# A change to a kernel

A Trainium2 kernel in Tile. Each change is traced through the code before it is run; then its result is given, and at the end why.

## The inputs

From the reference program:

~~~python
D_MODEL = 1024
BATCH = 1
SEQ = 1024
DEPTH = 2
HEAD_DIM = 64
N_GROUPS = 4
GROUP_WIDTH = D_MODEL // N_GROUPS
N_GROUP_HEADS = GROUP_WIDTH // HEAD_DIM
N_IN_SLICES = 13
D_IN = N_IN_SLICES * GROUP_WIDTH
D_FF = 4 * D_MODEL
CONV_WIDTH = 4
RG_LRU_C = 8.0
RET_CHUNK = 128
HGRN_CHUNK = 64
SB_BLOCK = 128
ROPE_BASE = 10000.0
LN_EPS = 1e-5
NORM_EPS = 1e-6
GATE_FLOOR = 1e-30
DEEPNORM_ALPHA = (2 * DEPTH) ** 0.25
DEEPNORM_BETA = (8 * DEPTH) ** -0.25
kernel_name = "hybrid_rglru_retention_stickbreak_hgrn2"
_drawn_inputs = setup_inputs
def setup_inputs(seed: int = 0) -> dict:
    key = jax.random.key(seed)
    ks = jax.random.split(key, 24)
    f32 = jnp.float32
    nrm = lambda k, shape, s: jax.random.normal(k, shape, f32) * s
    lam_u = jax.random.uniform(ks[10], (DEPTH, GROUP_WIDTH), f32, minval=0.9, maxval=0.999)
    lam_p = lam_u ** (1.0 / RG_LRU_C)
    return {
        "x": jax.random.normal(ks[0], (BATCH, SEQ, D_MODEL), f32),
        "ln_in_g": 1.0 + nrm(ks[1], (D_MODEL,), 0.02),
        "ln_in_b": nrm(ks[2], (D_MODEL,), 0.02),
        "w_in": nrm(ks[3], (DEPTH, D_MODEL, D_IN), D_MODEL ** -0.5),
        "conv_w": nrm(ks[4], (DEPTH, CONV_WIDTH, GROUP_WIDTH), CONV_WIDTH ** -0.5),
        "conv_b": nrm(ks[5], (DEPTH, GROUP_WIDTH), 0.02),
        "rg_wa": nrm(ks[6], (DEPTH, N_GROUP_HEADS, HEAD_DIM, HEAD_DIM), HEAD_DIM ** -0.5),
        "rg_ba": nrm(ks[7], (DEPTH, N_GROUP_HEADS, HEAD_DIM), 0.1),
        "rg_wx": nrm(ks[8], (DEPTH, N_GROUP_HEADS, HEAD_DIM, HEAD_DIM), HEAD_DIM ** -0.5),
        "rg_bx": nrm(ks[9], (DEPTH, N_GROUP_HEADS, HEAD_DIM), 0.1),
        "rg_lambda": jnp.log(lam_p) - jnp.log1p(-lam_p),
        "ret_norm_g": 1.0 + nrm(ks[11], (DEPTH, GROUP_WIDTH), 0.02),
        "hgrn_lb_logits": nrm(ks[12], (DEPTH, GROUP_WIDTH), 0.5),
        "hgrn_norm_g": 1.0 + nrm(ks[13], (DEPTH, GROUP_WIDTH), 0.02),
        "w_out": nrm(ks[14], (DEPTH, D_MODEL, D_MODEL), D_MODEL ** -0.5 * DEEPNORM_BETA),
        "ln1_g": 1.0 + nrm(ks[15], (DEPTH, D_MODEL), 0.02),
        "ln1_b": nrm(ks[16], (DEPTH, D_MODEL), 0.02),
        "w_up": nrm(ks[17], (DEPTH, D_MODEL, D_FF), D_MODEL ** -0.5),
        "w_down": nrm(ks[18], (DEPTH, D_FF, D_MODEL), D_FF ** -0.5 * DEEPNORM_BETA),
        "ln2_g": 1.0 + nrm(ks[19], (DEPTH, D_MODEL), 0.02),
        "ln2_b": nrm(ks[20], (DEPTH, D_MODEL), 0.02),
    }
def setup_inputs(seed=0):
    import zlib
    import numpy as np
    out = dict(_drawn_inputs(seed))
    spreads = {}
    factors = {'conv_b': 3.026, 'rg_ba': 8.0, 'rg_bx': 8.0, 'ret_norm_g': 8.0, 'hgrn_norm_g': 8.0}
    for name, (base, spread) in spreads.items():
        noise = np.random.default_rng([zlib.crc32(name.encode()), seed]).standard_normal(out[name].shape)
        drawn = base * np.exp(spread * noise) if base else spread * noise
        out[name] = __import__('jax').numpy.asarray(drawn.astype(out[name].dtype))
    for name, factor in factors.items():
        out[name] = (out[name] * factor).astype(out[name].dtype)
    return out
~~~

## The kernel

This version passes the check below. Parts that the changes do not touch are left out, as marked.

~~~python
from contextlib import ExitStack, nullcontext
import numpy as np
import concourse.bass as bass
import concourse.tile as tile
from concourse import mybir
from concourse._compat import with_exitstack
F32 = mybir.dt.float32
F32R = mybir.dt.float32r
BF16 = mybir.dt.bfloat16
U8 = mybir.dt.uint8
I32 = mybir.dt.int32
AF = mybir.ActivationFunctionType
ALU = mybir.AluOpType
AX = mybir.AxisListType
P = 128
S = 1024
DM = 1024
DEPTH = 2
KT = DM // P
NT = S // P
GW = 256
NH = 4
DH = 64
DFF = 4096
LN_EPS = 1e-5
NORM_EPS = 1e-6
GATE_FLOOR = 1e-30
ALPHA = (2 * DEPTH) ** 0.25
LEVELS = (1, 2, 4, 8, 16, 32)
NRAW, NW, NM, NZ = 2, 4, 13, 13
NPG, NPS, NPT, NPO = 3, 2, 2, 1
(A_X, A_G, R_Q, R_K, R_V, R_G, S_Q, S_K, S_V, D_Q, D_F, D_V, D_G) = range(13)
R_CW, R_CB, R_BA, R_BX, R_LAM, R_RG, R_HG, R_LB, N_ROWS = 0, 16, 20, 24, 28, 32, 36, 40, 44
@with_exitstack
def trunk_kernel(ctx, tc, x, ln_in_g, ln_in_b, w_in, conv_w, conv_b, rg_wa, rg_ba, rg_wx, rg_bx, rg_lambda,
# ... lines 36 to 38 left out
    V, A, T = nc.vector, nc.scalar, nc.tensor
    cpool = ctx.enter_context(tc.tile_pool(name="const", bufs=1))
    big = ctx.enter_context(tc.tile_pool(name="big", bufs=1))
    mid = ctx.enter_context(tc.tile_pool(name="mid", bufs=1))
    sm = ctx.enter_context(tc.tile_pool(name="small", bufs=8))
    pg = ctx.enter_context(tc.tile_pool(name="pg", bufs=NPG, space=bass.MemoryType.PSUM))
    pm = ctx.enter_context(tc.tile_pool(name="pm", bufs=1, space=bass.MemoryType.PSUM))
    dpool = ctx.enter_context(tc.tile_pool(name="spill", bufs=1, space=bass.MemoryType.DRAM))
    AHEAD = 3
    FIRST = ((0, 1), (1, 2), (2, 4), (4, 6), (6, 8))
    PROD = lambda s, n: t_m(s, n)
    def t_act(dt, shape, nm):
        return big.tile(shape, dt, tag="act", name=nm, bufs=8)
    def t_raw(nm):
        return big.tile([P, 1024], F32, tag="wraw", name=nm, bufs=NRAW)
    def t_w(nm):
        return big.tile([P, 1024], F32R, tag="w", name=nm, bufs=2 * NW)
    def t_z(shape, nm, dt=F32):
        return big.tile(shape, dt, tag="z", name=nm, bufs=NZ)
    def t_u(dt, shape, nm):
        return big.tile(shape, dt, tag="u", name=nm, bufs=4)
    def t_m(shape, nm):
        return mid.tile(shape, F32, tag="m", name=nm, bufs=NM)
    def t_s(shape, nm):
        return sm.tile(shape, F32, tag="s", name=nm, bufs=10)
    def p_g():
        return pg.tile([P, 512], F32, tag="g", name="pg")
    def p_s():
        return pm.tile([P, 512], F32, tag="s", name="ps", bufs=NPS)
    def p_t():
        return pm.tile([P, 512], F32, tag="t", name="pt", bufs=NPT)
    def p_o():
        return pm.tile([P, 512], F32, tag="o", name="po", bufs=NPO)
    def weave(*gens):
        gens = list(gens)
        while gens:
            gens = [g for g in gens if next(g, g) is not g]
    def boost():
        return tc.high_priority()
    K = {}
    K["eps"] = cpool.tile([P, 1], F32, name="eps")
    V.memset(K["eps"], LN_EPS)
    A.activation(t_s([P, 1], "warm"), K["eps"], AF.Sqrt)
    def bcast_rows(vec):
        t = t_z([P, DM], "lnp")
        nc.sync.dma_start(out=t, in_=vec.rearrange("(o d) -> o d", o=1).to_broadcast([P, DM]))
        return t
    def rsqrt_small(var, scale, eps, n, nm):
        ve = t_s([P, n], nm + "ve")
        V.tensor_scalar(out=ve, in0=var, scalar1=scale, scalar2=eps, op0=ALU.mult, op1=ALU.add)
        r, t = t_s([P, n], nm + "r"), t_s([P, n], nm + "t")
        V.tensor_scalar(out=r.bitcast(I32), in0=ve.bitcast(I32), scalar1=1, scalar2=None, op0=ALU.logical_shift_right)
        V.tensor_scalar(out=r.bitcast(I32), in0=r.bitcast(I32), scalar1=-1.0, scalar2=float(0x5F3759DF),
                        op0=ALU.mult, op1=ALU.add)
        for _ in range(3):
            V.tensor_tensor(out=t, in0=r, in1=r, op=ALU.mult)
            V.scalar_tensor_tensor(out=t, in0=t, scalar=-0.5, in1=ve, op0=ALU.mult, op1=ALU.mult)
            V.scalar_tensor_tensor(out=r, in0=t, scalar=1.5, in1=r, op0=ALU.add, op1=ALU.mult)
        return r
    def ln_stats(zs):
        n = len(zs)
        st, mv = t_s([P, n, 2, 6], "lnst"), t_s([P, n, 2], "lnmv")
        for i, z in enumerate(zs):
            for j in range(2):
                V.bn_stats(out=st[:, i, j, :], in_=z[:, 512 * j:512 * j + 512])
# ... lines 104 to 106 left out
        A.activation(r, var, AF.Sqrt, bias=K["eps"])
        V.tensor_scalar(out=ve, in0=var, scalar1=LN_EPS, scalar2=-0.5, op0=ALU.add, op1=ALU.mult)
        V.reciprocal(out=r, in_=r)
        V.tensor_tensor(out=t, in0=r, in1=r, op=ALU.mult)
        V.tensor_tensor(out=t, in0=t, in1=ve, op=ALU.mult)
        V.scalar_tensor_tensor(out=r, in0=t, scalar=1.5, in1=r, op0=ALU.add, op1=ALU.mult)
        return mv[:, :, 0], r
    def ln_unit(zs):
        mean, r = ln_stats(zs)
        for i, z in enumerate(zs):
            V.tensor_scalar(out=z, in0=z, scalar1=mean[:, i:i + 1], scalar2=r[:, i:i + 1], op0=ALU.subtract,
                            op1=ALU.mult)
    def ln_full(z, gb, bb, dst, last, eng):
        mean, r = ln_stats([z])
        if last:
            for i in range(2):
                c = slice(512 * i, 512 * i + 512)
                V.scalar_tensor_tensor(out=z[:, c], in0=z[:, c], scalar=mean, in1=gb[:, c], op0=ALU.subtract,
                                       op1=ALU.mult)
                V.scalar_tensor_tensor(out=z[:, c], in0=z[:, c], scalar=r, in1=bb[:, c], op0=ALU.mult, op1=ALU.add)
                nc.sync.dma_start(out=dst[:, c], in_=z[:, c])
        else:
            nb = t_s([P, 1], "lnnb")
            V.scalar_tensor_tensor(out=nb, in0=mean, scalar=-1.0, in1=r, op0=ALU.mult, op1=ALU.mult)
            A.activation(z, z, AF.Identity, scale=r, bias=nb)
            eng.tensor_tensor(out=z, in0=z, in1=gb, op=ALU.mult)
            nc.gpsimd.tensor_tensor(out=z, in0=z, in1=bb, op=ALU.add)
            nc.sync.dma_start(out=dst, in_=z)
    class Act:
        def __init__(self, nm):
            self.hi = [[None] * 2 for _ in range(2)]
            self.lo = [[None] * 2 for _ in range(2)]
            self.nm = nm
        def alloc(self, half, g):
            if self.hi[half][g] is None:
                self.hi[half][g] = t_act(F32R, [P, 4, 512], f"{self.nm}h{half}{g}")
                self.lo[half][g] = t_act(F32R, [P, 4, 512], f"{self.nm}l{half}{g}")
            return self.hi[half][g], self.lo[half][g]
        def get(self, which, kt, half):
            return (self.hi if which == 0 else self.lo)[half][kt // 4][:, kt % 4, :]
    def to_act(act, zs, nt, gcol, bcol):
        half, o, n = nt // 4, (nt % 4) * P, len(zs)
        kn = 4 // n
        for g in range(KT // kn):
            pt = p_t().rearrange("p (k c) -> p k c", k=kn)
            h32 = t_m([P, kn, n * P], "h32")
            for j in range(kn):
                k = kn * g + j
                for i in range(n):
                    T.transpose(pt[:, j, i * P:(i + 1) * P], zs[i][:, k * P:(k + 1) * P], ident)
                if n == 1 and j % 2:
                    V.tensor_scalar(out=h32[:, j, :], in0=pt[:, j, :], scalar1=gcol[:, k:k + 1],
                                    scalar2=bcol[:, k:k + 1], op0=ALU.mult, op1=ALU.add)
                else:
                    A.activation(h32[:, j, :], pt[:, j, :], AF.Identity, scale=gcol[:, k:k + 1], bias=bcol[:, k:k + 1])
            k0 = kn * g
            hi, lo = act.alloc(half, k0 // 4)
            hs, ls = [t[:, k0 % 4:k0 % 4 + kn, o:o + n * P] for t in (hi, lo)]
            A.activation(hs, h32, AF.Copy)
            V.tensor_tensor(out=ls, in0=h32, in1=hs.bitcast(F32), op=ALU.subtract)
    def split_w(raw, nm):
        hi, lo = t_w(nm + "h"), t_w(nm + "l")
        with boost():
            A.activation(hi, raw, AF.Copy)
            V.tensor_tensor(out=lo, in0=raw, in1=hi.bitcast(F32), op=ALU.subtract)
        return hi, lo
    def load_cols(w, cols, nm):
        parts = []
        for g in range(2):
            raw = t_raw(nm)
            rv = raw.rearrange("p (k c) -> p k c", k=4)
            o = 0
            for c0, n in cols:
                nc.sync.dma_start(out=rv[:, :, o:o + n],
                                  in_=w[512 * g:512 * g + 512, c0:c0 + n].rearrange("(k p) c -> p k c", p=P))
                o += n
            hi, lo = [t.rearrange("p (k c) -> p k c", k=4) for t in split_w(raw, nm)]
            parts += [(hi[:, k, :], lo[:, k, :]) for k in range(4)]
        return parts
    def load_rows(w, r0, nm):
        raw = t_raw(nm)
        nc.sync.dma_start(out=raw, in_=w[r0:r0 + P, :])
        return split_w(raw, nm)
    def mm3(ps, pairs):
        n = len(pairs)
        for i, ((ah, al), (bh, bl)) in enumerate(pairs):
            T.matmul(ps, ah, bh, start=(i == 0), stop=False)
            T.matmul(ps, ah, bl, start=False, stop=False)
            T.matmul(ps, al, bh, start=False, stop=(i == n - 1))
    def mm3_on(ps, pairs, first):
        n = len(pairs)
        for i, ((ah, al), (bh, bl)) in enumerate(pairs):
            for j, (a, b) in enumerate(((ah, bh), (ah, bl), (al, bh))):
                T.matmul(ps, a, b, start=(first and i == 0 and j == 0), stop=(i == n - 1 and j == 2),
                         skip_group_check=not first)
    def gemm_cm(w, mt, act, half):
        ps = p_g()
        c = slice(mt * P, mt * P + P)
        mm3(ps, [((w[k][0][:, c], w[k][1][:, c]), (act.get(0, k, half), act.get(1, k, half))) for k in range(KT)])
        return ps
    def gemm_tm(ps, w, act, nt):
        half, t = nt // 4, slice((nt % 4) * P, (nt % 4) * P + P)
        mm3(ps, [((act.get(0, k, half)[:, t], act.get(1, k, half)[:, t]), w[k])
                 for k in range(KT)])
    def gemm_tm_pair(w, act, pr):
        ps = p_g().rearrange("p (t c) -> p t c", t=2)
        for i in range(2):
            gemm_tm(ps[:, i, :], w, act, 2 * pr + i)
        return ps
    def rows_to_cols(col, rows):
        n = rows.shape[0]
        pt = p_t()
        T.transpose(pt[:, :n], rows, ident[:n, :n])
        A.activation(col, pt[:, :n], AF.Copy)
    def load_ln_params(nm, g, b, eng):
        g, b = [ap.rearrange("(r p) -> r p", p=P) if len(ap.shape) == 1 else ap.rearrange("l (k p) -> (l k) p", p=P)
                for ap in (g, b)]
        n = g.shape[0]
        rows = t_m([2 * n, P], "lnrow")
        for i, ap in enumerate((g, b)):
            eng.dma_start(out=rows[n * i:n * i + n, :], in_=ap)
        col = cpool.tile([P, 2 * n], F32, name=nm)
        rows_to_cols(col, rows)
        return col[:, :n], col[:, n:]
    def load_params():
        rows = t_m([N_ROWS, P], "prow")
        for r0, ap in ((R_CW, conv_w.rearrange("l w (k p) -> (l w k) p", p=P)),
                       (R_CB, conv_b.rearrange("l (k p) -> (l k) p", p=P)),
                       (R_BA, rg_ba.rearrange("l (k h) j -> (l k) (h j)", h=2)),
                       (R_BX, rg_bx.rearrange("l (k h) j -> (l k) (h j)", h=2)),
                       (R_LAM, rg_lambda.rearrange("l (k p) -> (l k) p", p=P)),
                       (R_RG, ret_norm_g.rearrange("l (k p) -> (l k) p", p=P)),
# ... lines 239 to 241 left out
        col = cpool.tile([P, N_ROWS], F32, name="pcol")
        rows_to_cols(col, rows)
        lam = col[:, R_LAM:R_LAM + 4]
        cf = cpool.tile([P, 2, 4], F32, name="cf")
        e = t_s([P, 4], "e")
        A.activation(e, lam, AF.Abs)
        A.activation(e, e, AF.Exp, scale=-1.0)
        V.tensor_scalar(out=e, in0=e, scalar1=1.0, scalar2=None, op0=ALU.add)
        A.activation(e, e, AF.Ln)
        V.scalar_tensor_tensor(out=e, in0=lam, scalar=0.0, in1=e, op0=ALU.min, op1=ALU.subtract)
        V.tensor_scalar(out=cf[:, 0, :], in0=e, scalar1=8.0, scalar2=0.0, op0=ALU.mult, op1=ALU.min)
        V.tensor_scalar(out=cf[:, 1, :], in0=cf[:, 0, :], scalar1=-1.0, scalar2=None, op0=ALU.mult)
        lg = col[:, R_LB:R_LB + 4].rearrange("p (l k) -> p l k", l=2)
        mx = t_s([P, 2], "mx")
        V.tensor_tensor(out=mx, in0=lg[:, 0, :], in1=lg[:, 1, :], op=ALU.max)
# ... lines 257 to 261 left out
        V.tensor_tensor(out=sme, in0=ex[:, 0, :], in1=ex[:, 1, :], op=ALU.add)
        V.reciprocal(out=sme, in_=sme)
        for l in range(2):
            V.tensor_tensor(out=ex[:, l, :], in0=ex[:, l, :], in1=sme, op=ALU.mult)
        lb = cpool.tile([P, 2, 2, 2], F32, name="lb")
        V.tensor_tensor(out=lb[:, 0, 0, :], in0=ex[:, 0, :], in1=ex[:, 0, :], op=ALU.subtract)
        V.tensor_tensor(out=lb[:, 0, 1, :], in0=ex[:, 0, :], in1=ex[:, 1, :], op=ALU.add)
        V.tensor_tensor(out=lb[:, 0, 1, :], in0=lb[:, 0, 1, :], in1=ex[:, 0, :], op=ALU.subtract)
        V.tensor_scalar(out=lb[:, 1], in0=lb[:, 0], scalar1=-1.0, scalar2=1.0, op0=ALU.mult, op1=ALU.add)
        return col, cf, lb
    def seg(s, kt=None):
        return [(s * GW, GW)] if kt is None else [(s * GW + kt * P, P)]
    def proj_d(l, act, vt, gt):
        def spread(dst, ps, pr, fn):
            pv = ps.rearrange("p t (hp h e) -> p t hp h e", hp=2, h=2)
            c0 = 4 * (pr % 2)
            dv = dst[pr // 2][:, c0:c0 + 4].rearrange("p (t par) hp e -> p t par hp e", par=2)
            for par in range(2):
                for h in range(2):
                    fn(dv[DH * h:DH * h + DH, :, par], pv[DH * par:DH * par + DH, :, :, h, :])
        def silu(d, s_):
            A.activation(d, s_, AF.Sigmoid)
            V.tensor_tensor(out=d, in0=s_, in1=d, op=ALU.mult)
# ... lines 285 to 293 left out
    def mixer_d(l, act, vt, gt):
# ... lines 295 to 312 left out
        def unit(hp, half, q, k, f, state):
# ... lines 314 to 317 left out
            def pairs():
                for c in range(8):
                    for h in range(2):
                        yield c, hr[h], slice(c * DH, (c + 1) * DH)
            def scores():
                ps = p_s().rearrange("p (c t) -> p c t", c=8)
                for c, r, cs in pairs():
                    T.matmul(ps[r, c, :], k[r, cs], q[r, cs], start=True, stop=True)
                return ps
            def sums(prod, n):
                ps = p_s()[:, :n]
                T.matmul(ps, K["ones"], prod[:, :n], start=True, stop=True)
                return ps
# ... lines 331 to 393 left out
            if half == 0:
                V.memset(st[:, 0, :], 0.0)
                s_out = sm.tile([P, DH], F32, tag="dso", name="dso", bufs=2)
# ... lines 397 to 436 left out
    def mixer_c(l, act):
        vt = t_u(F32, [P, 8, 256], "cv")
        def proj_v():
            w = load_cols(w_in[l], seg(S_V), "wc")
            for pr in range(4):
                A.activation(vt[:, 2 * pr:2 * pr + 2, :], gemm_tm_pair(w, act, pr), AF.Copy)
# ... lines 443 to 463 left out
        def block(hp, nb, q, k, po):
            L = (nb + 1) * P
# ... lines 466 to 505 left out
        def pair(hp, q, k):
            for half in range(2):
                po = p_o()
                for nb in range(4 * half, 4 * half + 4):
                    block(hp, nb, q, k, po)
                A.activation(y[:, hp, half * 512:half * 512 + 512], po, AF.Copy)
        q0, k0 = proj_qk(0)
# ... lines 513 to 520 left out
    def proj_b(l, act, which, dst):
        for s in which:
            i = (s - R_Q) % 2
            w = load_cols(w_in[l], seg(s), "wb")
            for pr in range(4):
                ps = gemm_tm_pair(w, act, pr)
                d = dst[pr][:, i]
                if s == R_G:
                    A.activation(d, ps, AF.Sigmoid)
                    V.tensor_tensor(out=d, in0=ps, in1=d, op=ALU.mult)
                else:
                    A.activation(d, ps, AF.Copy)
# ... lines 533 to 545 left out
    def mixer_b(l, qk, vg, y):
        st = sm.tile([P, 2, P], F32, tag="bst", name="bst", bufs=1)
# ... lines 548 to 609 left out
    def proj_a(l, act):
        xs, gs = [], []
        for kt in range(2):
            w = load_cols(w_in[l], seg(A_X, kt) + seg(A_G, kt), "wa")
            xa, g = t_z([P, S], "axa"), t_z([P, S], "ag")
            for half in range(2):
                hs = slice(512 * half, 512 * half + 512)
                A.activation(xa[:, hs], gemm_cm(w, 0, act, half), AF.Copy)
                A.activation(g[:, hs], gemm_cm(w, 1, act, half), AF.Gelu_apprx_tanh)
            xs.append(xa), gs.append(g)
        return xs, gs
    def mixer_a(l, xs, gs, y):
# ... lines 622 to 629 left out
        def pc(row, kt):
            return col[:, row + 2 * l + kt:row + 2 * l + kt + 1]
        def unit(kt, half):
# ... lines 633 to 635 left out
            def cw(w):
                return col[:, R_CW + 8 * l + 2 * w + kt:R_CW + 8 * l + 2 * w + kt + 1]
# ... lines 638 to 662 left out
            if half == 0:
                hs[kt] = sm.tile([P, 1], F32, tag="ahs", name="ahs", bufs=2)
# ... lines 665 to 669 left out
    def cload(nm, ap, dt=F32):
        K[nm] = cpool.tile(list(ap.shape), dt, name=nm)
        if dt == F32:
            nc.scalar.dma_start(out=K[nm], in_=ap)
        else:
            t = t_m(list(ap.shape), "c32")
            nc.scalar.dma_start(out=t, in_=ap)
            V.tensor_copy(K[nm], t)
    spill = dpool.tile([NT, P, DM], F32, name="spill")
    resid = dpool.tile([NT, P, DM], F32, name="resid")
    def residual_rows(g, b):
        r = bcast_rows(g), bcast_rows(b)
        for t in r:
            V.tensor_scalar(out=t, in0=t, scalar1=ALPHA, scalar2=None, op0=ALU.mult)
        return r
    def residual(z, gb, bb):
        V.tensor_tensor(out=z, in0=z, in1=gb, op=ALU.mult)
        V.tensor_tensor(out=z, in0=z, in1=bb, op=ALU.add)
    def residual_spilled(g, b):
        r = t_u(F32, [P, 2, DM], "rgb")
        for i, v in enumerate((g, b)):
            nc.gpsimd.dma_start(out=r[:, i], in_=v.rearrange("(o d) -> o d", o=1).to_broadcast([P, DM]))
        V.tensor_scalar(out=r, in0=r, scalar1=ALPHA, scalar2=None, op0=ALU.mult)
        for nt in range(NT):
            for j in range(2):
                c = slice(512 * j, 512 * j + 512)
                t = t_m([P, 512], "rs")
                nc.gpsimd.dma_start(out=t, in_=spill[nt][:, c])
                residual(t, r[:, 0, c], r[:, 1, c])
                nc.gpsimd.dma_start(out=resid[nt][:, c], in_=t)
    act = Act("x0")
    zs = [t_z([P, DM], "z") for _ in range(NT)]
    def load_x(nt):
        nc.sync.dma_start(out=zs[nt], in_=x[0, nt * P:(nt + 1) * P, :])
    ident = cpool.tile([P, P], F32, name="ident")
# ... lines 705 to 709 left out
    first = proj_d(0, act, vt, gt)
    next(first)
    for nt in range(2, NT):
# ... lines 713 to 722 left out
    ln1 = load_ln_params("lnc1", ln1_g, ln1_b, nc.gpsimd)
    ln2 = load_ln_params("lnc2", ln2_g, ln2_b, nc.gpsimd)
    res_g, res_b = ln_in_g, ln_in_b
    K["col"], K["cf"], K["lb"] = load_params()
    cload("diag", c_diag)
    K["ones"] = cpool.tile([P, P], F32, name="ones")
# ... lines 729 to 736 left out
    K["zero"] = cpool.tile([P, 1], F32, name="zero")
    V.memset(K["zero"], 0.0)
    for l in range(DEPTH):
# ... lines 740 to 745 left out
        ys[2] = mixer_c(l, act)
        qk = [t_z([P, 2, 2, 256], f"bqk{i}") for i in range(4)]
        proj_b(l, act, (R_Q, R_K), qk)
        rotary(qk)
        vg = [t_z([P, 2, 2, 256], f"bvg{i}") for i in range(4)]
        proj_b(l, act, (R_V,), vg)
        xs, gs = proj_a(l, act)
        ys[0] = t_u(F32, [P, 2, S], "ya")
        with boost():
            mixer_a(l, xs, gs, ys[0])
        proj_b(l, act, (R_G,), vg)
        ya = Act("y")
        def split_y(g, t0, n):
            half, o = t0 // 512, t0 % 512
            hi, lo = ya.alloc(half, g // 2)
            ks = slice(2 * (g % 2), 2 * (g % 2) + 2)
            src = ys[g][:, :, t0:t0 + n]
            A.activation(hi[:, ks, o:o + n], src, AF.Copy)
            V.tensor_tensor(out=lo[:, ks, o:o + n], in0=src, in1=hi[:, ks, o:o + n].bitcast(F32), op=ALU.subtract)
        for half in range(2):
            for g in (3, 2, 0):
                split_y(g, 512 * half, 512)
        ys[1] = t_u(F32, [P, 2, S], "yb")
        with boost():
            for pr, _ in enumerate(mixer_b(l, qk, vg, ys[1])):
                split_y(1, 256 * pr, 256)
        if dbg is not None and l == dbg[0]:
            for g in range(4):
                nc.sync.dma_start(out=dbg[1][g], in_=ys[g])
        zs = []
        for nt in range(NT):
            z = t_z([P, DM], "z")
            nc.sync.dma_start(out=z, in_=resid[nt])
            zs.append(z)
        gb, bb = residual_rows(ln1_g[l], ln1_b[l])
        act = Act("m")
        for cqs in ((0, 1), (2,), (3,)):
            ws = [load_cols(w_out[l], [(cq * 256, 256)], "wo") for cq in cqs]
            for nt in range(NT):
                for i, cq in enumerate(cqs):
                    ps = p_g()[:, :256]
                    gemm_tm(ps, ws[i], ya, nt)
                    zc = zs[nt][:, cq * 256:cq * 256 + 256]
                    V.tensor_tensor(out=zc, in0=zc, in1=ps, op=ALU.add)
                if cqs[-1] == 3 and nt % 2:
                    ln_unit(zs[nt - 1:nt + 1])
                    to_act(act, zs[nt - 1:nt + 1], nt - 1, *[c[:, 8 * l:8 * l + 8] for c in ln1])
        for z in zs:
            residual(z, gb, bb)
        nxt = Act("x") if l + 1 < DEPTH else None
        NCH = DFF // 512
        def up_chunk(c, sink):
            wu = [None, None]
            for i, half in ((0, 0), (1, 0), (0, 1), (1, 1)) if c == 0 else ((0, 0), (0, 1), (1, 0), (1, 1)):
                if wu[i] is None:
                    wu[i] = load_cols(w_up[l], [(c * 512 + i * 256, 256)], "wu")
                for f in range(2):
                    sink(i, half, f, gemm_cm(wu[i], f, act, half))
        def chunk_fast(c):
            base = [[[None] * 2 for _ in range(2)] for _ in range(2)]
            def sink(i, half, f, ps):
                r, u = t_m([P, 512], "mr"), t_m([P, 512], "mu")
                A.activation(r, ps, AF.Relu)
                V.tensor_tensor(out=u, in0=ps, in1=r, op=ALU.mult)
                base[half][i][f] = u
            up_chunk(c, sink)
            raw = [[None] * 2 for _ in range(2)]
            def load_b(j, k):
                raw[j][k] = t_z([P, 2, 512], f"wd{j}{k}")
                r0 = c * 512 + 256 * j
                nc.sync.dma_start(out=raw[j][k], in_=w_down[l][r0:r0 + 256, 512 * k:512 * k + 512].rearrange(
                    "(f p) d -> p f d", p=P))
            for jk in ((0, 0), (1, 0), (0, 1), (1, 1)):
                load_b(*jk)
            (a11, a12), (a21, a22) = base
            (b11, b12), (b21, b22) = raw
            def op_a(src):
                t = t_u(F32R, [P, 2, 2, 512], "sa")
                for f in range(2):
                    A.activation(t[:, 0, f], src[f], AF.Copy)
                    V.tensor_tensor(out=t[:, 1, f], in0=src[f], in1=t[:, 0, f].bitcast(F32), op=ALU.subtract)
                return t
            def op_b(src):
                hi, lo = split_w(src.rearrange("p f d -> p (f d)"), "wd")
                return [t.rearrange("p (f d) -> p f d", f=2) for t in (hi, lo)]
            def sub(out, x, y):
                V.tensor_tensor(out=out, in0=x, in1=y, op=ALU.subtract)
            def product(a, b, bank, first, *sums):
                for i in range(4):
                    t = slice(i * P, i * P + P)
                    ps = bank(i)
                    mm3_on(ps, [((a[:, 0, f, t], a[:, 1, f, t]), (b[0][:, f, :], b[1][:, f, :])) for f in range(2)], first)
                    for th, d in sums:
                        zc = zs[4 * th + i][:, 512 * d:512 * d + 512]
                        V.tensor_tensor(out=zc, in0=zc, in1=ps, op=ALU.add)
            x = [p_s(), p_s(), p_t(), p_t()]
            fresh = lambda i: p_g()
            product(op_a(a11), op_b(b11), lambda i: x[i], True, (0, 0))
            product(op_a(a12), op_b(b21), fresh, True, (0, 0))
            s1 = t_z([P, 2, 512], "s1")
            for f in range(2):
                V.tensor_tensor(out=s1[:, f], in0=a21[f], in1=a22[f], op=ALU.add)
            sv = [s1[:, 0], s1[:, 1]]
            sub(b11, b12, b11)
            product(op_a(sv), op_b(b11), fresh, True, (1, 1), (0, 1))
            for f in range(2):
                sub(sv[f], sv[f], a11[f])
            sub(b11, b22, b11)
            product(op_a(sv), op_b(b11), lambda i: x[i], False, (0, 1))
            for f in range(2):
                sub(a21[f], a11[f], a21[f])
            sub(b12, b22, b12)
            product(op_a(a21), op_b(b12), lambda i: x[i], False, (1, 1))
            sub(b21, b21, b11)
            product(op_a(a22), op_b(b21), lambda i: x[i], False, (1, 0))
            for f in range(2):
                sub(a12[f], a12[f], sv[f])
            product(op_a(a12), op_b(b22), fresh, True, (0, 1))
        def chunk_last(c):
            us = [(t_u(F32R, [P, 2, S], "uh"), t_u(F32R, [P, 2, S], "ul")) for _ in range(2)]
            def sink(i, half, f, ps):
                ru = t_z([P, 2, 512], "mru")
                r, u = ru[:, 0], ru[:, 1]
                A.activation(r, ps, AF.Relu)
                V.tensor_tensor(out=u, in0=ps, in1=r, op=ALU.mult)
                s = slice(half * 512, half * 512 + 512)
                uh, ul = us[i]
                A.activation(uh[:, f, s], u, AF.Copy)
                V.tensor_tensor(out=ul[:, f, s], in0=u, in1=uh[:, f, s].bitcast(F32), op=ALU.subtract)
            up_chunk(c, sink)
            if nxt is None:
                gb, bb = bcast_rows(ln2_g[l]), bcast_rows(ln2_b[l])
            ws = [load_rows(w_down[l], c * 512 + i * P, "wd") for i in range(4)]
            for nt in range(NT):
                t = slice(nt * P, nt * P + P)
                for n in range(2):
                    ps = p_g()
                    o = slice(n * 512, n * 512 + 512)
                    mm3(ps, [((us[i][0][:, f, t], us[i][1][:, f, t]), (ws[2 * i + f][0][:, o], ws[2 * i + f][1][:, o]))
                             for i in range(2) for f in range(2)])
                    zc = zs[nt][:, o]
                    with boost() if nxt is None and nt == NT - 1 else nullcontext():
                        V.tensor_tensor(out=zc, in0=zc, in1=ps, op=ALU.add)
                if nxt is None:
                    with boost() if nt == NT - 1 else nullcontext():
                        ln_full(zs[nt], gb, bb, out[0, nt * P:(nt + 1) * P, :], nt == NT - 1,
                                nc.gpsimd if nt % 2 else V)
                elif nt % 2:
                    zp = zs[nt - 1:nt + 1]
                    ln_unit(zp)
                    to_act(nxt, zp, nt - 1, *[c[:, 8 * l:8 * l + 8] for c in ln2])
                    for i in range(2):
                        nc.sync.dma_start(out=spill[nt - 1 + i], in_=zp[i])
        for c in range(NCH - 1):
            chunk_fast(c)
        chunk_last(NCH - 1)
        act = nxt
        res_g, res_b = ln2_g[l], ln2_b[l]
def constants():
    f32 = np.float32
    ident = np.eye(P, dtype=f32)
    neg = np.where(np.arange(P)[None, :] < np.arange(P)[:, None], 0.0, -1e30).astype(f32)
    i = np.arange(DH)
    lm = np.zeros((P, len(LEVELS), DH), f32)
    for n, m in enumerate(LEVELS):
        kb, qb = i[:, None] // m, i[None, :] // m
        lm[:, n, :] = np.tile((qb % 2 == 1) & (kb == qb - 1), (2, 1))
    lm[:, 0, :32] = np.tile(i[:, None] == 2 * i[None, :32], (2, 1))
    lm[:, 1, :] = np.tile((i[:, None, None, None] == 4 * i[None, None, :16, None] + i[None, :2, None, None])
                          & (i[None, None, None, :2] >= 0), (2, 1, 1, 1)).reshape(P, DH)
    diag = np.tile(np.eye(DH, dtype=f32), (2, 1))
    lg = np.log1p(-np.exp2(-5.0 - np.arange(NH))).astype(f32).astype(np.float64)
    pos = np.arange(P, dtype=np.float64)
    dec = np.where(pos[:, None, None] <= pos[None, None, :], np.exp(-P * lg)[None, :, None], 0.0).astype(f32)
    dec = np.ascontiguousarray(dec.reshape(P, 2, 2, P).transpose(0, 2, 1, 3))
    gam = np.exp(P * lg).astype(f32)
    gcol = np.zeros((P, 2), f32)
    for h in range(NH):
        gcol[DH * (h % 2):DH * (h % 2) + DH, h // 2] = gam[h]
    inv = np.power(10000.0, -np.arange(0, DH, 2) / DH).astype(f32)
    ang = (np.arange(S, dtype=f32)[:, None] * inv[None, :]).astype(f32).astype(np.float64)
    cs = np.stack([np.cos(ang), np.sin(ang)])
    qd, kd = np.exp(lg[None, :] * (pos[:, None] + 1)), np.exp(lg[None, :] * (P - 1 - pos[:, None])) / 8.0
    rot = np.zeros((4, 2, P, 2, 2, NH, 32), f32)
    for pr in range(4):
        for t in range(2):
            c = cs[:, (2 * pr + t) * P:(2 * pr + t + 1) * P, :]
            for w, d in enumerate((qd, kd)):
                rot[pr, w, :, :, t] = np.einsum("ypd,ph->pyhd", c, d)
    rot = rot.reshape(4, 2, P, 2, 8, 32)
    return dict(c_ident=ident, c_neg16=neg, c_lmask=lm, c_diag=diag,
                c_decay=dec, c_rot=rot, c_gam=gcol)
_INS = ['x', 'ln_in_g', 'ln_in_b', 'w_in', 'conv_w', 'conv_b', 'rg_wa', 'rg_ba', 'rg_wx', 'rg_bx', 'rg_lambda',
        'ret_norm_g', 'hgrn_lb_logits', 'hgrn_norm_g', 'w_out', 'ln1_g', 'ln1_b', 'w_up', 'w_down', 'ln2_g', 'ln2_b']
_OUTS = [((1, S, DM), 'float32')]
TCARGS = dict(schedule_with_timeline_sim=True)
def kernel(**inputs):
    import concourse.bacc as _bacc
    from concourse.bass_utils import run_bass_kernel_spmd as _run
    nc = _bacc.Bacc("TRN2", target_bir_lowering=False, num_devices=1, dynamic_dma_scratch_size=1024)
    arrays, args = {}, []
    given = {name: np.ascontiguousarray(inputs[name]) for name in _INS}
    given.update(constants())
    for name, a in given.items():
        arrays[f"in_{name}_dram"] = a
        args.append(nc.dram_tensor(f"in_{name}_dram", a.shape, mybir.dt.from_np(a.dtype), kind="ExternalInput").ap())
    for i, (shape, dtype) in enumerate(_OUTS):
        dt = mybir.dt.from_np(np.dtype(dtype))
        args.append(nc.dram_tensor(f"out_{i}_dram", shape, dt, kind="ExternalOutput").ap())
# ... lines 955 to 959 left out
~~~

## The check

Each version is built for the chip and then run in the instruction-level simulator with its race detector on. The run must end, and the outputs must be finite and agree with the reference within bounds. A version can fail by a data race, a semaphore race, a deadlock, NaN or inf, wrong values, a read of memory that it has not written, or a refusal by the build. The simulator fills memory that was never written with NaN and refuses most reads of bytes that still belong to an earlier tile. Tile gives a tile its slot at its first write; tiles of one tag take their slots in the order in which the code first writes them, while other ready work may be reordered; a deadlock over slots is found when the kernel is built. The race detector takes semaphore waits and drains, with what follows from them, as order. Queue order serves between TensorE's matmuls and transposes, except in the row-tile case below; on another engine it does not order a compute instruction's write after an earlier compute instruction's read, whatever the distance. It also counts as data races, when nothing orders them, two engines on one PSUM bank and 32-partition quadrant, reads included; two matmuls from different row tiles of one tiling mode into one bank and quadrant; and two Pool instructions in which different Q7 cores both read or both write the same 16 partitions, the cores being counted from each operand's start partition. A wait on an engine's compute instruction covers its earlier compute instructions. Most reads of SBUF or PSUM bytes last written under another tensor's name are refused, padding included.

## Change 1, to the kernel above

~~~diff
--- before.py
+++ after.py
@@ -144,14 +144,18 @@
             return self.hi[half][g], self.lo[half][g]
         def get(self, which, kt, half):
             return (self.hi if which == 0 else self.lo)[half][kt // 4][:, kt % 4, :]
-    def to_act(act, zs, nt, gcol, bcol):
+    def to_act(act, zs, nt, gcol, bcol, keep=None):
         half, o, n = nt // 4, (nt % 4) * P, len(zs)
         kn = 4 // n
         for g in range(KT // kn):
             pt = p_t().rearrange("p (k c) -> p k c", k=kn)
-            h32 = t_m([P, kn, n * P], "h32")
+            k0 = kn * g
+            if keep is None:
+                h32 = t_m([P, kn, n * P], "h32")
+            else:
+                h32 = keep[half][k0 // 4][:, k0 % 4:k0 % 4 + kn, o:o + n * P]
             for j in range(kn):
-                k = kn * g + j
+                k = k0 + j
                 for i in range(n):
                     T.transpose(pt[:, j, i * P:(i + 1) * P], zs[i][:, k * P:(k + 1) * P], ident)
                 if n == 1 and j % 2:
@@ -159,7 +163,6 @@
                                     scalar2=bcol[:, k:k + 1], op0=ALU.mult, op1=ALU.add)
                 else:
                     A.activation(h32[:, j, :], pt[:, j, :], AF.Identity, scale=gcol[:, k:k + 1], bias=bcol[:, k:k + 1])
-            k0 = kn * g
             hi, lo = act.alloc(half, k0 // 4)
             hs, ls = [t[:, k0 % 4:k0 % 4 + kn, o:o + n * P] for t in (hi, lo)]
             A.activation(hs, h32, AF.Copy)
@@ -779,6 +782,7 @@
             zs.append(z)
         gb, bb = residual_rows(ln1_g[l], ln1_b[l])
         act = Act("m")
+        keep = [[t_u(F32, [P, 4, 512], f"f{h}{g}") for g in range(2)] for h in range(2)]
         for cqs in ((0, 1), (2,), (3,)):
             ws = [load_cols(w_out[l], [(cq * 256, 256)], "wo") for cq in cqs]
             for nt in range(NT):
@@ -789,93 +793,222 @@
                     V.tensor_tensor(out=zc, in0=zc, in1=ps, op=ALU.add)
                 if cqs[-1] == 3 and nt % 2:
                     ln_unit(zs[nt - 1:nt + 1])
-                    to_act(act, zs[nt - 1:nt + 1], nt - 1, *[c[:, 8 * l:8 * l + 8] for c in ln1])
-        for z in zs:
-            residual(z, gb, bb)
+                    to_act(act, zs[nt - 1:nt + 1], nt - 1, *[c[:, 8 * l:8 * l + 8] for c in ln1], keep)
         nxt = Act("x") if l + 1 < DEPTH else None
         NCH = DFF // 512
-        def up_chunk(c, sink):
+        def t_base(i, j):
+            return big.tile([P, 2, 512], F32, tag="w", name=f"u{i}{j}", bufs=2 * NW)
+        def square(t):
+            A.activation(t, t, AF.Relu)
+            A.activation(t, t, AF.Square)
+        def sub(out, x, y):
+            V.tensor_tensor(out=out, in0=x, in1=y, op=ALU.subtract)
+        def add(out, x, y):
+            V.tensor_tensor(out=out, in0=x, in1=y, op=ALU.add)
+        def run(steps):
+            steps[0][0]()
+            for i, (_, work) in enumerate(steps):
+                if i + 1 < len(steps):
+                    steps[i + 1][0]()
+                work()
+        def up_plain(c):
+            base = [[t_base(i, j) for j in range(2)] for i in range(2)]
             wu = [None, None]
-            for i, half in ((0, 0), (1, 0), (0, 1), (1, 1)) if c == 0 else ((0, 0), (0, 1), (1, 0), (1, 1)):
-                if wu[i] is None:
-                    wu[i] = load_cols(w_up[l], [(c * 512 + i * 256, 256)], "wu")
+            for j, half in ((0, 0), (1, 0), (0, 1), (1, 1)):
+                if wu[j] is None:
+                    wu[j] = load_cols(w_up[l], [(c * 512 + j * 256, 256)], "wu")
                 for f in range(2):
-                    sink(i, half, f, gemm_cm(wu[i], f, act, half))
-        def chunk_fast(c):
-            base = [[[None] * 2 for _ in range(2)] for _ in range(2)]
-            def sink(i, half, f, ps):
-                r, u = t_m([P, 512], "mr"), t_m([P, 512], "mu")
-                A.activation(r, ps, AF.Relu)
-                V.tensor_tensor(out=u, in0=ps, in1=r, op=ALU.mult)
-                base[half][i][f] = u
-            up_chunk(c, sink)
-            raw = [[None] * 2 for _ in range(2)]
-            def load_b(j, k):
-                raw[j][k] = t_z([P, 2, 512], f"wd{j}{k}")
+                    u = base[half][j][:, f]
+                    A.activation(u, gemm_cm(wu[j], f, act, half), AF.Relu)
+                    A.activation(u, u, AF.Square)
+            return base
+        sd = [[dpool.tile([P, 4, 512], F32R, name=f"sd{l}{i}{p}") for p in range(2)] for i in range(4)]
+        def sums_of_input():
+            (f11, f12), (f21, f22) = keep
+            for j in range(2):
+                v11, v12, v21, v22 = [t[:, 2 * j:2 * j + 2, :] for t in (f11, f12, f21, f22)]
+                def put(i, src):
+                    hi, lo = [t_z([P, 2, 512], f"sx{p}", F32R) for p in range(2)]
+                    A.activation(hi, src, AF.Copy)
+                    sub(lo, src, hi.bitcast(F32))
+                    for p, t in enumerate((hi, lo)):
+                        nc.gpsimd.dma_start(out=sd[i][p][:, 2 * j:2 * j + 2, :], in_=t)
+                add(v22, v21, v22)
+                put(0, v22)
+                sub(v22, v22, v11)
+                put(1, v22)
+                sub(v21, v11, v21)
+                put(2, v21)
+                sub(v12, v12, v22)
+                put(3, v12)
+        def fetch(i, alloc):
+            ts = [alloc(F32R, [P, 4, 512], f"s{i}{p}") for p in range(2)]
+            for p in range(2):
+                nc.gpsimd.dma_start(out=ts[p], in_=sd[i][p])
+            return ts
+        def act_pair(half, g):
+            return [act.hi[half][g], act.lo[half][g]]
+        def up_steps(c, fixed, moving, done):
+            base = [[None] * 2 for _ in range(2)]
+            x, y, z_ = [], [], []
+            b, op = {}, {}
+            def load(j, k):
+                t = t_raw(f"wu{j}{k}").rearrange("p (k c) -> p k c", k=4) if j == 0 else t_z([P, 4, 256], f"wu{j}{k}")
+                r0, c0 = 512 * j, c * 512 + 256 * k
+                nc.sync.dma_start(out=t, in_=w_up[l][r0:r0 + 512, c0:c0 + 256].rearrange("(k p) c -> p k c", p=P))
+                b[j, k] = t
+            def split(t):
+                hi, lo = split_w(t.rearrange("p k c -> p (k c)"), "wu")
+                op["w"] = [v.rearrange("p (k c) -> p k c", k=4) for v in (hi, lo)]
+            def prods(w, xs, banks, first):
+                for f in range(2):
+                    fs = slice(f * P, f * P + P)
+                    mm3_on(banks[f], [((w[0][:, k, fs], w[1][:, k, fs]), (xs[0][:, k, :], xs[1][:, k, :]))
+                                      for k in range(4)], first)
+            def ev(fn):
+                for f in range(2):
+                    fn(f)
+            def step(prep, xs, banks, first, after):
+                w = []
+                def p_():
+                    prep()
+                    w.append(op["w"])
+                def r_():
+                    prods(w[0], xs(), banks(), first)
+                    after()
+                return p_, r_
+            def t_new(i, j):
+                base[i][j] = t_base(i, j)
+                return base[i][j]
+            def p1():
+                for jk in ((0, 0), (0, 1), (1, 1), (1, 0)):
+                    load(*jk)
+                split(b[0, 0])
+            def p5():
+                sub(b[0, 0], b[0, 1], b[0, 0])
+                split(b[0, 0])
+            def p6():
+                sub(b[0, 0], b[1, 1], b[0, 0])
+                split(b[0, 0])
+            def p7():
+                sub(b[0, 1], b[1, 1], b[0, 1])
+                split(b[0, 1])
+            def p4():
+                sub(b[1, 0], b[1, 0], b[0, 0])
+                split(b[1, 0])
+            def a1():
+                t = t_new(0, 0)
+                ev(lambda f: A.activation(t[:, f], x[f], AF.Copy))
+            def a5():
+                t = t_new(1, 1)
+                ev(lambda f: A.activation(t[:, f], y[f], AF.Copy))
+                moving[0] = fetch(3, t_act)
+            def a6():
+                t = t_new(0, 1)
+                ev(lambda f: A.activation(t[:, f], x[f], AF.Copy))
+            def sum_square(i, j, banks):
+                t = base[i][j]
+                ev(lambda f: add(t[:, f], t[:, f], banks[f]))
+                square(t)
+                done(i, j)
+            def a3():
+                if c + 1 < NCH:
+                    moving[0] = fetch(0, t_act)
+                sum_square(0, 1, y)
+            def a4():
+                t = t_new(1, 0)
+                ev(lambda f: A.activation(t[:, f], x[f], AF.Relu))
+                A.activation(t, t, AF.Square)
+                done(1, 0)
+            def fresh(banks, *allocs):
+                def f_():
+                    banks.extend(a() for a in allocs)
+                    return banks
+                return f_
+            return base, [
+                step(p1, lambda: act_pair(0, 0), fresh(x, p_g, p_g), True, a1),
+                step(p5, lambda: moving[0], fresh(y, p_t, p_t), True, a5),
+                step(p6, lambda: fixed[0], lambda: x, False, a6),
+                step(lambda: split(b[1, 0]), lambda: act_pair(0, 1), fresh(z_, p_g, p_o), True, lambda: sum_square(0, 0, z_)),
+                step(p7, lambda: fixed[1], lambda: x, False, lambda: sum_square(1, 1, x)),
+                step(lambda: split(b[1, 1]), lambda: moving[0], lambda: y, False, a3),
+                step(p4, lambda: act_pair(1, 1), lambda: x, False, a4)]
+        def down_steps(c, base):
+            b, op, s_ = {}, {}, []
+            x = []
+            def load(j, k):
+                t = t_raw(f"wd{j}{k}").rearrange("p (f d) -> p f d", f=2) if j == 0 else t_z([P, 2, 512], f"wd{j}{k}")
                 r0 = c * 512 + 256 * j
-                nc.sync.dma_start(out=raw[j][k], in_=w_down[l][r0:r0 + 256, 512 * k:512 * k + 512].rearrange(
-                    "(f p) d -> p f d", p=P))
-            for jk in ((0, 0), (1, 0), (0, 1), (1, 1)):
-                load_b(*jk)
-            (a11, a12), (a21, a22) = base
-            (b11, b12), (b21, b22) = raw
-            def op_a(src):
-                t = t_u(F32R, [P, 2, 2, 512], "sa")
+                nc.sync.dma_start(out=t, in_=w_down[l][r0:r0 + 256, 512 * k:512 * k + 512].rearrange("(f p) d -> p f d", p=P))
+                b[j, k] = t
+            def prep(a, w):
+                av = []
                 for f in range(2):
-                    A.activation(t[:, 0, f], src[f], AF.Copy)
-                    V.tensor_tensor(out=t[:, 1, f], in0=src[f], in1=t[:, 0, f].bitcast(F32), op=ALU.subtract)
-                return t
-            def op_b(src):
-                hi, lo = split_w(src.rearrange("p f d -> p (f d)"), "wd")
-                return [t.rearrange("p (f d) -> p f d", f=2) for t in (hi, lo)]
-            def sub(out, x, y):
-                V.tensor_tensor(out=out, in0=x, in1=y, op=ALU.subtract)
-            def product(a, b, bank, first, *sums):
-                for i in range(4):
-                    t = slice(i * P, i * P + P)
-                    ps = bank(i)
-                    mm3_on(ps, [((a[:, 0, f, t], a[:, 1, f, t]), (b[0][:, f, :], b[1][:, f, :])) for f in range(2)], first)
-                    for th, d in sums:
-                        zc = zs[4 * th + i][:, 512 * d:512 * d + 512]
-                        V.tensor_tensor(out=zc, in0=zc, in1=ps, op=ALU.add)
-            x = [p_s(), p_s(), p_t(), p_t()]
-            fresh = lambda i: p_g()
-            product(op_a(a11), op_b(b11), lambda i: x[i], True, (0, 0))
-            product(op_a(a12), op_b(b21), fresh, True, (0, 0))
-            s1 = t_z([P, 2, 512], "s1")
-            for f in range(2):
-                V.tensor_tensor(out=s1[:, f], in0=a21[f], in1=a22[f], op=ALU.add)
-            sv = [s1[:, 0], s1[:, 1]]
-            sub(b11, b12, b11)
-            product(op_a(sv), op_b(b11), fresh, True, (1, 1), (0, 1))
-            for f in range(2):
-                sub(sv[f], sv[f], a11[f])
-            sub(b11, b22, b11)
-            product(op_a(sv), op_b(b11), lambda i: x[i], False, (0, 1))
-            for f in range(2):
-                sub(a21[f], a11[f], a21[f])
-            sub(b12, b22, b12)
-            product(op_a(a21), op_b(b12), lambda i: x[i], False, (1, 1))
-            sub(b21, b21, b11)
-            product(op_a(a22), op_b(b21), lambda i: x[i], False, (1, 0))
-            for f in range(2):
-                sub(a12[f], a12[f], sv[f])
-            product(op_a(a12), op_b(b22), fresh, True, (0, 1))
-        def chunk_last(c):
-            us = [(t_u(F32R, [P, 2, S], "uh"), t_u(F32R, [P, 2, S], "ul")) for _ in range(2)]
-            def sink(i, half, f, ps):
-                ru = t_z([P, 2, 512], "mru")
-                r, u = ru[:, 0], ru[:, 1]
-                A.activation(r, ps, AF.Relu)
-                V.tensor_tensor(out=u, in0=ps, in1=r, op=ALU.mult)
-                s = slice(half * 512, half * 512 + 512)
-                uh, ul = us[i]
-                A.activation(uh[:, f, s], u, AF.Copy)
-                V.tensor_tensor(out=ul[:, f, s], in0=u, in1=uh[:, f, s].bitcast(F32), op=ALU.subtract)
-            up_chunk(c, sink)
+                    hi, lo = [mid.tile([P, 512], F32R, tag="m", name=f"sa{p}", bufs=NM) for p in range(2)]
+                    A.activation(hi, a[:, f], AF.Copy)
+                    sub(lo, a[:, f], hi.bitcast(F32))
+                    av.append((hi, lo))
+                hi, lo = split_w(w.rearrange("p f d -> p (f d)"), "wd")
+                op["a"], op["w"] = av, [v.rearrange("p (f d) -> p f d", f=2) for v in (hi, lo)]
+            def step(pre, operands, bank, first, *sums):
+                got = []
+                def p_():
+                    pre()
+                    prep(*operands())
+                    got.append((op["a"], op["w"]))
+                def r_():
+                    a, w = got[0]
+                    if not x:
+                        x.extend((p_s(), p_s(), p_t(), p_t()))
+                    for i in range(4):
+                        t = slice(i * P, i * P + P)
+                        ps = x[i] if bank == "x" else p_g()
+                        mm3_on(ps, [((a[f][0][:, t], a[f][1][:, t]), (w[0][:, f, :], w[1][:, f, :])) for f in range(2)], first)
+                        for th, d in sums:
+                            zc = zs[4 * th + i][:, 512 * d:512 * d + 512]
+                            add(zc, zc, ps)
+                return p_, r_
+            def loads():
+                for jk in ((0, 0), (1, 0), (0, 1), (1, 1)):
+                    load(*jk)
+            def p5():
+                s_.append(t_z([P, 2, 512], "s1"))
+                add(s_[0], base[1][0], base[1][1])
+                sub(b[0, 0], b[0, 1], b[0, 0])
+            def p6():
+                sub(s_[0], s_[0], base[0][0])
+                sub(b[0, 0], b[1, 1], b[0, 0])
+            def p3():
+                sub(base[0][1], base[0][1], s_[0])
+            def p7():
+                sub(base[1][0], base[0][0], base[1][0])
+                sub(b[0, 1], b[1, 1], b[0, 1])
+            def p4():
+                sub(b[1, 0], b[1, 0], b[0, 0])
+            nop = lambda: None
+            return [
+                step(loads, lambda: (base[0][0], b[0, 0]), "x", True, (0, 0)),
+                step(nop, lambda: (base[0][1], b[1, 0]), "f", True, (0, 0)),
+                step(p5, lambda: (s_[0], b[0, 0]), "f", True, (1, 1), (0, 1)),
+                step(p6, lambda: (s_[0], b[0, 0]), "x", False, (0, 1)),
+                step(p3, lambda: (base[0][1], b[1, 1]), "f", True, (0, 1)),
+                step(p7, lambda: (base[1][0], b[0, 1]), "x", False, (1, 1)),
+                step(p4, lambda: (base[1][1], b[1, 0]), "x", False, (1, 0))]
+        def last_down(c, us):
             if nxt is None:
                 gb, bb = bcast_rows(ln2_g[l]), bcast_rows(ln2_b[l])
-            ws = [load_rows(w_down[l], c * 512 + i * P, "wd") for i in range(4)]
+            ws = []
+            for i in range(4):
+                r0 = c * 512 + i * P
+                if i == 2:
+                    raw = t_raw("wd")
+                    nc.sync.dma_start(out=raw, in_=w_down[l][r0:r0 + P, :])
+                    hi, lo = [t_z([P, 1024], f"wd{p}", F32R) for p in range(2)]
+                    A.activation(hi, raw, AF.Copy)
+                    sub(lo, raw, hi.bitcast(F32))
+                    ws.append((hi, lo))
+                else:
+                    ws.append(load_rows(w_down[l], r0, "wd"))
             for nt in range(NT):
                 t = slice(nt * P, nt * P + P)
                 for n in range(2):
@@ -896,9 +1029,29 @@
                     to_act(nxt, zp, nt - 1, *[c[:, 8 * l:8 * l + 8] for c in ln2])
                     for i in range(2):
                         nc.sync.dma_start(out=spill[nt - 1 + i], in_=zp[i])
-        for c in range(NCH - 1):
-            chunk_fast(c)
-        chunk_last(NCH - 1)
+        base = up_plain(0)
+        sums_of_input()
+        for z in zs:
+            residual(z, gb, bb)
+        moving = [None]
+        fixed = [fetch(1, t_u), fetch(2, t_u)]
+        moving[0] = fetch(0, t_act)
+        steps = down_steps(0, base)
+        for c in range(1, NCH - 1):
+            base, up = up_steps(c, fixed, moving, lambda i, j: None)
+            steps += up + down_steps(c, base)
+        us = []
+        def done(i, j):
+            if not us:
+                us.extend([(t_u(F32R, [P, 2, S], "uh"), t_u(F32R, [P, 2, S], "ul")) for _ in range(2)])
+            t, cols = base_last[i][j], slice(i * 512, i * 512 + 512)
+            for f in range(2):
+                hi, lo = us[j][0][:, f, cols], us[j][1][:, f, cols]
+                A.activation(hi, t[:, f], AF.Copy)
+                sub(lo, t[:, f], hi.bitcast(F32))
+        base_last, up = up_steps(NCH - 1, fixed, moving, done)
+        run(steps + up)
+        last_down(NCH - 1, us)
         act = nxt
         res_g, res_b = ln2_g[l], ln2_b[l]
 def constants():
~~~

### Trace

1. The hunks, in order.
   - `to_act` gains `keep`. `h32` then becomes a slice of a "u" tile instead of an "m" tile, and `k0` moves up.
   - `keep` holds four `t_u(F32, [P, 4, 512])` tiles, passed to the ln1 `to_act` call. `residual` over `zs` moves later.
   - `up_chunk`, `chunk_fast` and `chunk_last` go. `t_base` (tag "w", [P,2,512] F32, `bufs=2 * NW`), `square`, `sub`, `add`, `run` and `up_plain` come in.
   - New: DRAM tiles `sd`, `sums_of_input`, `fetch`, `up_steps` (tags wraw, z, w, act, g, t, o) and `down_steps` (tags m, w, z, s, t, g).
   - `last_down` puts one weight pair in "z". The driver chains the `down_steps` and `up_steps` lists through `run`, with `us` in "u".

2. Does `keep` receive every byte before it is read? In ln1 calls n = 2, so kn = 2 and g = 0..3. Then k0 = 0, 2, 4, 6 gives `keep[half][0][:, 0:2]`, `[:, 2:4]`, then `keep[half][1]` likewise. For nt-1 = 0, 2, 4, 6, o is 0, 256, 0, 256, with width 256. All four [P,4,512] tiles are filled under their own name before `sums_of_input` reads them. The ln2 call leaves `keep=None`, so it still has its "m" tile.

3. Do four more "u" tiles fit? "u" has 4 slots of 8 KiB. The printed `ys` tiles are last read by `split_y` (and by `dbg`, if given), before the w_out GEMM. `keep` is last read in `sums_of_input`; `fetch(1, t_u)` and `fetch(2, t_u)` take those four slots afterwards. In the last chunk, `done(0, 0)` first writes `us[0]` at step 4, after `fixed[0]` had its last read at step 3. `done(1, 1)` first writes `us[1]` after the `fixed[1]` products of step 5. The order of first writes agrees with the order of releases, so "u" closes.

4. Does "act" run out? `act` "m" holds 8 of 8. `up_steps` uses pairs (0,0), (0,1) and (1,1) only, so pair (1,0) is last read in `up_plain` and its two slots serve `moving[0] = fetch(0, t_act)`. `a5` fetches 3 after step 2's products have read the old `moving`; `a3` fetches 0 again after step 6's. Two moving tiles live at a time makes 6 + 2 = 8, which fits exactly.

5. Are the `sd` names distinct with `bufs=1`? The pool call gives no tag, only `name=f"sd{l}{i}{p}"`. `cload` likewise makes many simultaneously live constants in a `bufs=1` pool by name, so each of those constants has its own slot. Each `sd` tile is written for j = 0 and 1 (k columns 0:2 and 2:4) before `fetch` reads all of it; Tile tracks that dependency.

6. Tag "w" is now shared by weights and `base`. Its capacity is `2 * NW` = 8 slots of 4 KiB. Each `load_cols` runs g = 0, 1, and each `split_w` makes a hi and a lo, so one `load_cols` takes 4 slots. `up_plain` runs `(j, half)` = (0,0), (1,0), (0,1), (1,1). The first writes in code order:
   - #1-#4: `wu[0]` g0 hi, g0 lo, g1 hi, g1 lo.
   - #5: `base[0][0]`, by `A.activation(u, gemm_cm(...), AF.Relu)` at (0,0).
   - #6-#9: `wu[1]` g0 hi, g0 lo, g1 hi, g1 lo.
   - #10: `base[0][1]`, at (1,0).
   - #11: `base[1][0]`, at (0,1).

7. Can a slot come free before #9? Slots 1-8 hold #1-#8. `base[0][0]` is read much later, in `down_steps(0, base)`. `wu[0]` is needed again at (0,1) for both f = 0 and f = 1; each f reads its own columns of all four tiles through `w[k][0][:, c]` and `w[k][1][:, c]`, k = 0..7. So none of #1-#4 is released until the f = 1 GEMM of (0,1) has read it. `wu[1]` tiles are needed at (1,0) and (1,1). Earlier w_out weights can all have been released, which only makes the 8 slots available in the first place.

8. Could the scheduler bring the (0,1) GEMMs forward, since their operands are ready? The "g" tag has `NPG` = 3 PSUM slots, first written in code order: g1, g2 for (0,0); g3, g4 for (1,0); g5, g6 for (0,1).
   - g1 and g2 are evacuated into `base[0][0]` and go free.
   - g3 and g4 start, since k = 0..3 use #6 and #7. At k = 4, `T.matmul(ps, ah, bh, ...)` and `T.matmul(ps, ah, bl, ...)` read #8, but `T.matmul(ps, al, bh, ...)` needs the lo tile #9. Both stay open.
   - g5 can take the third slot and complete from `wu[0]`. Its evacuation is the first write of `base[1][0]`, w tile #11, which comes behind #9 and #10.
   - g6 needs a "g" slot: g3 and g4 wait on #9, and g5 waits on #11 and so on #9.

   Without g6, `wu[0]` is not released and #9 has no slot. The cycle is #9 → `wu[0]` release → g6 → g5 evacuation or g3/g4 completion → #9.

9. Does `boost()` in `split_w` break the cycle? Priority does not change the order of first writes within a tag. Even if `wu[1]` came ahead of #5, 4 + 4 weights would fill all eight slots; g1 and g2 would then wait for `base[0][0]`, g3 would take the last bank, and no (0,1) GEMM could start. The old `chunk_fast` in the same loop order put `u` in "m" (13 slots), so its two weight sets exactly filled "w". Moving the result into "w" makes the ninth live tile.

10. Remaining places, briefly. `up_steps` splits one [P,1024] block at a time (2 slots), so its "w" pressure is lighter than in `up_plain`. `mm3_on(..., first=False)` accumulates into banks x and y with the matching columns; in Trainium skill terms (the PSUM page), a matmul without `first_mm` adds where the bits are set. Step 4's `p_g, p_o` are separate banks, so their `first_mm` clears do not reach x or y. `square` is Relu then Square in place on SBUF, legal for ScalarE. The left-out lines do not bear on step 8.

11. Weighing: the tags "u" and "act" close, the DRAM tiles are ordered, and the arithmetic was not followed to an error. The "w" tag in `up_plain(0)` needs nine live tiles in eight slots, and the only release lies behind the tile that is waiting, on every schedule that keeps first-write order. This is met in layer 0 while the kernel is built, before any value exists. The forecast is a deadlock over slots.

Verdict before the run: it deadlocks (chance of passing: 4 in 100).

### Result

The version deadlocked.

~~~text
DeadlockException: Deadlock detected!
Tile wd01_6680 (needed by I-6681, InstDMACopy from kernel.py::942) is waiting for a slot of tag 'wraw' of pool 'big' (bufs=2); all of that tag's slots are held by wd00_6676, wu_6424.
Tile wul_6427 (needed by I-6429, InstTensorTensor from kernel.py::174) is waiting for a slot of tag 'w' of pool 'big' (bufs=8); all of that tag's slots are held by u00_6348, wuh_6354, wuh_6360, wuh_6420, wuh_6426, wul_6355, wul_6361, wul_6421.
Tile pg_6511 (needed by I-6512, InstMatmult from kernel.py::196) is waiting for a slot of tag 'g' of pool 'pg' (bufs=3); all of that tag's slots are held by pg_6430, pg_6457, pg_6484.
Tile s00_6672 (needed by I-6674, InstDMACopy from kernel.py::847) is waiting for a slot of tag 'act' of pool 'big' (bufs=8); all of that tag's slots are held by mh00_5982, mh01_6002, mh10_6200, mh11_6220, ml00_5983, ml01_6003, ml10_6201, ml11_6221.
If the tiles on a line above must be live at the same time, raise bufs= for their tag or give some of them another tag.
  line 1108, in kernel: with tile.TileContext(nc, **TCARGS) as tc:
~~~

## Trying a fix

Steps 6 to 8 found it. `wul_6427` is their #9, `u00_6348` their #5, and the other seven holders their #1 to #4 and #6 to #8; `pg_6430`, `pg_6457` and `pg_6484` are g3, g4 and g5. Finishing j = 0 before loading `wu[1]` breaks the cycle.

~~~diff
--- before.py
+++ after.py
@@ -815,5 +815,5 @@
             base = [[t_base(i, j) for j in range(2)] for i in range(2)]
             wu = [None, None]
-            for j, half in ((0, 0), (1, 0), (0, 1), (1, 1)):
+            for j, half in ((0, 0), (0, 1), (1, 0), (1, 1)):
                 if wu[j] is None:
                     wu[j] = load_cols(w_up[l], [(c * 512 + j * 256, 256)], "wu")
~~~

Both j = 0 results now get "w" slots first, so `wu[0]` can be released; two results, then four, beside `wu[1]` make at most eight. The waits on "wraw", "g" and "act" follow from that one. Later counts also close: four bases and two splits fill "w", "z" peaks at 13, "act" at 8. Space is unchanged. The risk is a hidden race or value fault in the chained steps, though their seven products recount to the right sums. Chance of passing: 85 in 100.

The patched version passed the check.

The run confirms that finishing j = 0 before loading `wu[1]` lets the build order everything, and that the later uses of "w", "z" and "act" close; the patched version was not run on a chip. It cures the fault for the check. The wait on "g" does not only follow from the one on "w": as step 8 says, it is a link of the cycle, since `wu[0]` is not released until g6 has a slot. Given up is the chance to run the `(1, 0)` products before half 1 of `act` is ready; nothing else of the change is lost, and no other place needs mending.

## Why change 1 failed

The rule is the stated Tile rule: tiles of one tag get slots in the order of their first writes, so a tile waiting for a slot also holds back every later tile of its tag. When every release that could serve the waiting tile depends on that tile or on such a later one, through other tags or not, none comes. Before the change the same loop order was safe in `chunk_fast`, because `u` came from `t_m`, 13 slots, and the two weight sets had "w" to themselves.

On a chip. The build stops while the instructions are being ordered, so no program exists and nothing reaches a chip.

The trace in hindsight. Steps 6 to 8 decided it, and the message confirms them.

Step 1 is false in "`down_steps` (tags m, w, z, s, t, g)": there are seven tags, since its `load` calls `t_raw` for j = 0, which is "wraw". The message's first line shows a `down_steps` load waiting on that tag.

Step 10 leaves out that `run` prepares one step ahead, so that two splits, 4 slots of "w", stand beside up to four bases.

Of the "u" tiles written before `keep`, step 3 covers only the printed `ys` tiles; the mixers are partly left out. The failing build did not get through all the stages that steps 3 to 5 close on paper; the patched version built and ran them.

To carry over. When a change moves long-lived results into a tag that already holds other live tiles, list that tag's first writes in code order, count the tiles live together against `bufs`, and follow what must finish (PSUM slots included) before one is released.
